# A change to a kernel

A Trainium2 kernel in Tile. Each change is traced through the code before it is run; then its result is given, and at the end why.

## The inputs

From the reference program:

~~~python
D_MODEL = 1024
BATCH = 1
SEQ = 128
DEPTH = 1
DEC_BATCH = 1
DEC_SEQ = 512
PAST_LEN = 256
GRID_W = 64
HEAD_DIM = 64
MIX_A = D_MODEL // 2
MIX_B = D_MODEL // 4
MIX_C = D_MODEL - MIX_A - MIX_B
N_HEADS_A = MIX_A // (2 * HEAD_DIM)
KEY_DIM_B = HEAD_DIM
VAL_DIM_B = HEAD_DIM
N_HEADS_B = MIX_B // VAL_DIM_B
N_HEADS_C = MIX_C // HEAD_DIM
N_KV_C = N_HEADS_C // 2
GQA_GROUP = N_HEADS_C // N_KV_C
D_FF = 4 * D_MODEL
Q_BLOCK = 128
CHUNK = 64
ROPE_THETA = 10000.0
ROPE_AXIS_PAIRS = HEAD_DIM // 4
ALPHA = (2 * DEPTH) ** 0.25
BETA = (8 * DEPTH) ** -0.25
LN_EPS = 1e-6
RMS_EPS = 1e-6
F_MIN = 1e-6
PROJ_SIZES = (MIX_A, MIX_A, MIX_A,
              N_HEADS_B * KEY_DIM_B, N_HEADS_B * KEY_DIM_B,
              N_HEADS_B * KEY_DIM_B,
              N_HEADS_B * VAL_DIM_B, N_HEADS_B * VAL_DIM_B,
              MIX_C, N_KV_C * HEAD_DIM, N_KV_C * HEAD_DIM)
N_IN = sum(PROJ_SIZES)
kernel_name = 'hybrid_diffusion_diffattn_hgrn2_gqa_step'
~~~

The reference program's inputs, by name, type and shape:

~~~text
x_prompt: float32 [1, 128, 1024]
x_sample: float32 [1, 512, 1024]
cache_a_k: float32 [1, 1, 256, 4, 2, 64]
cache_a_v: float32 [1, 1, 256, 4, 128]
cache_c_k: float32 [1, 1, 256, 2, 64]
cache_c_v: float32 [1, 1, 256, 2, 64]
state_b_fwd: float32 [1, 1, 4, 64, 64]
state_b_bwd: float32 [1, 1, 4, 64, 64]
c: float32 [1, 1024]
c_ctx: float32 [1024]
w_ada: float32 [1, 1024, 6144]
b_ada: float32 [1, 6144]
w_in: float32 [1, 1024, 3328]
w_out: float32 [1, 1024, 1024]
lam_q1: float32 [1, 64]
lam_k1: float32 [1, 64]
lam_q2: float32 [1, 64]
lam_k2: float32 [1, 64]
subln_g: float32 [1, 128]
lb_logits_fwd: float32 [1, 256]
lb_logits_bwd: float32 [1, 256]
gnorm_g: float32 [1, 64]
qnorm_g: float32 [1, 64]
knorm_g: float32 [1, 64]
ln1_g: float32 [1, 1024]
ln1_b: float32 [1, 1024]
ln2_g: float32 [1, 1024]
ln2_b: float32 [1, 1024]
w_ff1: float32 [1, 1024, 4096]
w_ff2: float32 [1, 4096, 1024]
~~~

## The kernel

This version passes the check below. Parts that the changes do not touch are left out, as marked.

~~~python
import itertools
import math
from contextlib import ExitStack
import numpy as np
import concourse.bass as bass
import concourse.tile as tile
from concourse import mybir
from concourse._compat import with_exitstack
F32 = mybir.dt.float32
F32R = mybir.dt.float32r
U8 = mybir.dt.uint8
AF = mybir.ActivationFunctionType
ALU = mybir.AluOpType
AX = mybir.AxisListType
PSUM = bass.MemoryType.PSUM
P = 128
D = 1024
NK = D // P
NTOK = 640
NT = NTOK // P
NLAT = 512
NPAST = 256
NKEY = NLAT + NPAST
NKC = NKEY // P
HD = 64
NHA = 4
NHB = 4
DFF = 4 * D
NF = DFF // P
HALF = NTOK // 2
ALPHA = 2.0 ** 0.25
LAM_INIT = 0.8 - 0.6 * math.exp(0.0)
EPS = 1e-6
F_MIN = 1e-6
LN_FLOOR = 1e-19
LAM_MAX = 1e24
X_FLOOR = -40.0
QSCALE = HD ** -0.5
CH = 64
NCH = NTOK // CH
LEVELS = (32, 16, 8)
GROUPS = ((0, 2), (2, 3))
GMAX = 3 * P
# ... lines 44 to 50 stand in the diff
COL_C = 2816
def f32(ap):
    return ap.bitcast(F32)
@with_exitstack
def hybrid_layer_kernel(ctx: ExitStack, tc: tile.TileContext, T):
    nc = tc.nc
# ... lines 57 to 63 stand in the diff
    sel = ctile("sel", [P, 2 * P], F32R)
    grows = ctile("grows", [P, D], F32R)
    eps = ctile("eps", [P, 1])
# ... lines 67 to 85 stand in the diff
            r0 = row0 + s * kper * P
            for c0, w in cols:
                nc.sync.dma_start(
                    rv[:, :, off : off + w],
                    src[r0 : r0 + kper * P, c0 : c0 + w].rearrange("(k p) n -> p k n", p=P),
                )
                off += w
            hv = hi.rearrange("p (k n) -> p k n", n=n)
            if swap:
                for k in range(kper):
                    h_, l_ = (v[:, k, 0:256].rearrange("p (h d c) -> p d h c", d=2, h=2) for v in (hv, lv))
                    split(h_, l_, rv[:, k, 0:256].rearrange("p (d h c) -> p d h c", d=2, h=2))
                if n > 256:
                    split(hv[:, :, 256:n], lv[:, :, 256:n], rv[:, :, 256:n])
            else:
                split(hi, lo, raw)
            for k in range(kper):
                out.append((hv[:, k, :], lv[:, k, :]))
        return out
    def mm3(ps, s, m, start, stop):
        PE.matmul(ps, s[0], m[0], start=start, stop=False)
        PE.matmul(ps, s[0], m[1], start=False, stop=False)
        PE.matmul(ps, s[1], m[0], start=False, stop=stop)
    def xcols(k, c0, n):
        return (xh[:, k, c0 : c0 + n], xl[:, k, c0 : c0 + n])
    cs = ctile("cs", [P, NK, MC])
    def ada_rows(r, ps, parts, bias=None):
        n = r.shape[1]
        for k in range(NK):
            g = k % 4 * MC
            PE.matmul(ps[g : g + MC, 0:n], cs[:, k, :], parts[k], start=(k < 4), stop=(k >= 4))
        if bias is None:
            A.copy(r, ps[:, 0:n])
        else:
            V.tensor_tensor(r, ps[:, 0:n], bias, op=ALU.add)
    masks = ctile("masks", [P, 4, CH], U8)
    sc1 = ctile("sc1", [P, NK, 2])
    sh1 = ctile("sh1", [P, NK, 2])
    sc2 = ctile("sc2", [P, NK, 2])
    sh2 = ctile("sh2", [P, NK, 2])
    colc = ctile("colc", [P, 37])
    selc = ctile("selc", [P, 2])
    lows = ctile("lows", [P, 1])
    big = ctx.enter_context(ExitStack())
    mixed_pool = big.enter_context(tc.tile_pool(name="mixp", bufs=1))
    mixed = mixed_pool.tile([P, NK, NTOK], F32, tag="mixed", name="mixed")
# ... lines 132 to 135 left out
    startps = ExitStack()
    NXT, NMISC, NADA = 1, 1, 1
    pp = startps.enter_context(tc.tile_pool(name="startps", bufs=1, space=PSUM, reuse_waits="tile"))
    with ExitStack() as sctx:
        sp = sctx.enter_context(tc.tile_pool(name="startsb", bufs=1, reuse_waits="tile"))
# ... lines 141 to 153 left out
        A.activation(sg, ps0[:, 0:16], AF.Exp, scale=-1.0)
# ... lines 155 to 160 left out
        V.tensor_tensor(selc, ident[:, 0:2], ident[:, 32:34], op=ALU.add)
        V.tensor_tensor(selc, selc, ident[:, 64:66], op=ALU.add)
        V.tensor_tensor(selc, selc, ident[:, 96:98], op=ALU.add)
        def ada_load(j):
            parts = []
            for s in range(2):
                raw = sp.tile([P, 4, 2, P], F32, tag="adar0", name=f"adaw{j}_{s}", bufs=12)
                for i, c0 in enumerate((D + j * P, j * P)):
                    nc.sync.dma_start(
                        raw[:, :, i, :],
                        T["w_ada"][s * 512 : (s + 1) * 512, c0 : c0 + P].rearrange("(k p) n -> p k n", p=P),
                    )
                parts += [raw[:, k].rearrange("p a b -> p (a b)") for k in range(4)]
            return parts
        def x_load(j):
            x_j = sp.tile([P, NT, P], F32, tag="x", name=f"x{j}", bufs=4)
            csl = slice(j * P, (j + 1) * P)
            nc.sync.dma_start(x_j[:, 0, :], T["x_prompt"][:, csl])
            nc.sync.dma_start(x_j[:, 1:NT, :], T["x_sample"][:, csl].rearrange("(t p) n -> p t n", p=P))
# ... lines 180 to 183 left out
        for j in range(ahead):
            ada_q.append(ada_load(j))
            x_q.append(x_load(j))
        acc = [pp.tile([P, 512], F32, tag=f"acc{i}", name=f"acc{i}") for i in range(5)]
        w01 = []
        def first_load(s):
            w01.extend(wslots(f"wfq{s}", T["w_in"], ((COL_FF, P), (COL_FB, P), (COL_QB, P)), 2, row0=s * 2 * P, nslot=1, swap=True))
        def first_gemm(j, cols):
            for i in cols:
                h, l = (w[:, i * P : (i + 1) * P] for w in w01[j])
                for st, mv, first, last in ((h, xh, True, False), (h, xl, False, False), (l, xh, False, True)):
                    PE.matmul(acc[i][:, 0:384], st, mv[:, j, 0:384], start=first and j == 0, stop=last and j == NK - 1)
                    PE.matmul(acc[3 + i // 2][:, i % 2 * 256 : i % 2 * 256 + 256], st, mv[:, j, 384:NTOK],
                              start=first and j == 0 and i != 1, stop=last and j == NK - 1 and i > 0,
                              skip_group_check=True)
        with tc.manual_schedule(engines={mybir.EngineType.PE}):
            for j in range(NK):
# ... lines 201 to 203 left out
                if j + ahead < NK:
                    ada_q.append(ada_load(j + ahead))
                    x_q.append(x_load(j + ahead))
# ... lines 207 to 221 left out
                r = sp.tile([P, 2 * P], F32, tag="adar", name=f"adar{j}", bufs=2)
                ada_rows(r, pp.tile([P, 512], F32, tag="ada", name=f"psada_s{j}", bufs=NADA), ada)
                px = pp.tile([P, 512], F32, tag="xt", name=f"psx{j}", bufs=NXT)
                for t in range(1, NT):
# ... lines 226 to 232 left out
                V.tensor_scalar(sc1[:, j, :], pm[:, P : P + 2], b1c[:, 8 + j : 9 + j], 1.0, op0=ALU.add, op1=ALU.add)
                V.tensor_scalar(sh1[:, j, :], pm[:, P + 2 : P + 4], b1c[:, j : j + 1], None, op0=ALU.add)
                xm = sp.tile([P, NTOK], F32, tag="xm", name=f"xm{j}", bufs=2)
                A.activation(xm[:, 0:P], pm[:, 0:P], AF.Identity, scale=sc1[:, j, 1:2], bias=sh1[:, j, 1:2])
                A.activation(xm[:, P:NTOK], px, AF.Identity, scale=sc1[:, j, 0:1], bias=sh1[:, j, 0:1])
                split(xh[:, j, :], xl[:, j, :], xm)
                if j >= LAG:
                    first_gemm(j - LAG, (1, 2))
            for j in range(NK - LAG, NK):
                first_gemm(j, range(3))
    p1 = big.enter_context(tc.tile_pool(name="p1", bufs=1, reuse_waits="tile"))
# ... lines 244 to 251 left out
    def b_tile(h):
        return mixed[:, 5, :] if h == 2 else p1t(("b_b0", "b_b1", "", "u3")[h], [P, NTOK], name=f"b_b{h}")
    bk, bb, bq = {}, {}, {}
    for i, kind in enumerate("bbq"):
        dst = b_tile(i) if kind == "b" else p1t("u4", [P, NTOK], name="b_q0")
        for sl, ps in ((slice(0, 384), acc[i][:, 0:384]), (slice(384, NTOK), acc[3 + i // 2][:, i % 2 * 256 : i % 2 * 256 + 256])):
            if kind == "b":
                V.tensor_scalar_max(dst[:, sl], ps, X_FLOOR)
            else:
                A.copy(dst[:, sl], ps)
# ... lines 262 to 265 left out
    startps.close()
    pps = big.enter_context(tc.tile_pool(name="p1ps", bufs=2, space=PSUM, reuse_waits="tile"))
    scanm = p1t("u11", [P, NTOK], name="scanm")
# ... lines 269 to 280 left out
    V.tensor_reduce(lows, id4[:, :, 1, :], axis=AX.XY, op=ALU.add, negate=True)
    selw = p1t("selw", [P, 2])
    V.tensor_reduce(selw, id4[:, :, :, 0:2].rearrange("p j b v -> p v j b"), axis=AX.XY, op=ALU.add)
    for v in range(2):
        V.tensor_scalar(sel[:, v * P : (v + 1) * P], ident, 0.0, selw[:, v : v + 1], op0=ALU.mult, op1=ALU.add)
# ... lines 286 to 288 left out
    def lam_():
        lamv = p1t("tmp", [P, 4, HD], bufs=3, name="lamv")
        for i, nm in enumerate(("lam_q1", "lam_k1", "lam_q2", "lam_k2")):
            nc.gpsimd.dma_start(lamv[:, i, :], T[nm].to_broadcast([P, HD]))
        lprod = p1t("tmp", [P, 2, HD], bufs=3, name="lprod")
        V.tensor_tensor(lprod, lamv[:, 0::2, :], lamv[:, 1::2, :], op=ALU.mult)
        V.tensor_reduce(lam[:, 0:2], lprod, axis=AX.X, op=ALU.add)
        A.activation(lam[:, 0:2], lam[:, 0:2], AF.Exp)
        V.tensor_tensor(lam[:, 2:3], lam[:, 0:1], lam[:, 1:2], op=ALU.subtract)
# ... lines 298 to 310 left out
    V.tensor_tensor(lbt[:, 0, :], colc[:, 17:21], colc[:, 17:21], op=ALU.subtract)
# ... lines 312 to 314 left out
    V.tensor_tensor(lbt[:, 3, :], lbt[:, 2, :], lbt[:, 2, :], op=ALU.subtract)
    V.tensor_scalar(lbt[:, 4, :], lbt[:, 3, :], -1.0, 1.0, op0=ALU.mult, op1=ALU.add)
    def fm_gemm(ps, wk, c0, a):
        sl = slice(a * HALF, (a + 1) * HALF)
        for k in range(NK):
            mm3(ps[:, 0:HALF], (wk[k][0][:, c0 : c0 + P], wk[k][1][:, c0 : c0 + P]), (xh[:, k, sl], xl[:, k, sl]),
                k == 0, k == NK - 1)
    def sigmoid_(t):
        A.activation(t, t, AF.Exp, scale=-1.0)
        A.activation(t, t, AF.Ln, bias=one)
        A.activation(t, t, AF.Exp, scale=-1.0)
    def gates(h):
        x = b = bb[h]
        k = mixed[:, 4, :] if h == 2 else p1t(("b_k0", "b_k1", "", "ao")[h], [P, NTOK], name=f"b_k{h}")
        sigmoid_(x)
        V.tensor_scalar(x, x, lbt[:, 4, h : h + 1], lbt[:, 3, h : h + 1], op0=ALU.mult, op1=ALU.add)
        V.tensor_scalar_max(x, x, F_MIN)
        V.tensor_scalar(k, x, -1.0, 1.0, op0=ALU.mult, op1=ALU.add)
        A.activation(x, x, AF.Ln)
        V.tensor_tensor_scan(b[0:HD], scanm[0:HD], x[0:HD], 0.0, op0=ALU.mult, op1=ALU.add)
        V.tensor_tensor_scan(b[HD:P, ::-1], scanm[HD:P], x[HD:P, ::-1], 0.0, op0=ALU.mult, op1=ALU.add)
        bk[h] = k
    def fm_half(name, wk, c0, a, evac):
        ps = ps_mm(f"ps{name}{a}")
# ... lines 339 to 353 left out
        V.tensor_tensor(q, q, t, op=ALU.mult)
    def tok_gemm(name, c0, dst, eng):
        wk = wslots(f"w{name}", T["w_in"], ((c0, 256),), 4)
# ... lines 357 to 371 left out
    for st in sts:
# ... lines 373 to 377 left out
    def b_scores(h):
# ... lines 379 to 381 left out
        src = bq[h // 2][(h % 2) * HD : (h % 2 + 1) * HD, :]
# ... lines 383 to 387 left out
        st = sts[h % 2]
# ... lines 389 to 398 left out
        V.tensor_tensor(qhat, qhat, q, op=ALU.mult)
        khts = []
        for p0, npair in GROUPS:
# ... lines 402 to 404 left out
            sl = slice(t0, t0 + n)
# ... lines 406 to 413 left out
            pt = ps_o(f"pskht{h}{p0}")
# ... lines 415 to 419 left out
            def blocks(dst, kt, qt, w, first, rows_=slice(0, P)):
                for i in range(n // w):
                    o = i * w % P
                    tc_ = slice(i * w, (i + 1) * w)
                    c0 = i * w // P * CH + i * w % CH
# ... lines 425 to 465 left out
    def b_state(h, parts):
        hc, att, qhat, dec, st, stn, khts = parts
# ... lines 468 to 487 left out
    def b_out(h, parts):
        hc, att, qhat, dec, st, stn, khts = parts
# ... lines 490 to 492 left out
        with tc.manual_schedule(engines={mybir.EngineType.PE}):
# ... lines 494 to 496 left out
            for c in range(NCH):
                PE.matmul(d(c), qhat[:, c * CH : (c + 1) * CH], st[:, c, :], start=False, stop=c >= NCH - 2,
                          skip_group_check=True)
# ... lines 500 to 502 left out
    def b_final():
# ... lines 504 to 511 left out
        A.activation(ss, ss, AF.Ln, scale=1.0 / HD, bias=eps)
        A.activation(ss, ss, AF.Exp, scale=-0.5)
# ... lines 514 to 517 left out
        V.tensor_tensor(sq, sq, g1, op=ALU.mult)
        V.tensor_tensor(o1, o1, sq, op=ALU.mult)
        for i in range(2):
            pt = ps_s(f"psbt{i}")
# ... lines 522 to 533 left out
        V.tensor_tensor(dst, dst, tmp, op=ALU.add)
# ... lines 535 to 542 left out
        g.src = (ck, cv)
# ... lines 544 to 548 left out
        for dst, src in zip((g.ck, g.cv), g.src):
# ... lines 550 to 563 left out
        for lo, n, srcs in ((0, NLAT, [z[:, g.kcol : g.kcol + P] for z in g.z[1:]]),
                            (NLAT, NPAST, [g.ck[:, 0, :], g.ck[:, 1, :]])):
# ... lines 566 to 572 left out
    def queries(g, pairs):
        if not hasattr(g, "q"):
            g.q = {}
        for j, (col, ms) in enumerate(pairs):
# ... lines 577 to 579 left out
            for hf, (tag, m) in enumerate(ms):
                qd = p1t(g.qtags[tag], [P, NLAT], F32R, name=f"q{g.name}{tag}")
                ql = p1t(g.ltags[tag], [P, NLAT], F32R, name=f"ql{g.name}{tag}")
                src = pq[hf * HD : (hf + 1) * HD, :]
# ... lines 584 to 587 left out
                V.scalar_tensor_tensor(ql[r], src, QSCALE, f32(qd[r]), op0=ALU.mult, op1=ALU.subtract)
                A.mul(qd[o], src, QSCALE)
                g.q[tag] = (qd, ql, m)
    def ctx_qk(g, qcols, kcol):
# ... lines 592 to 594 left out
        for i, c in enumerate(list(qcols) + [kcol]):
            PE.transpose(pc[:, i * P : (i + 1) * P], g.z[0][:, c : c + P], ident)
        A.mul(g.cqk[:, 0:n, :].rearrange("p a b -> p (a b)"), pc[:, 0 : n * P], QSCALE)
        A.copy(g.cqk[:, 2, :], pc[:, n * P : (n + 1) * P])
    def softmax_map(g, tag, t, sm, col, name):
        qd, ql, m = g.q[tag]
        ps = ps_s(f"pss{name}")
        qs = slice((t - 1) * P, t * P)
        for lo, n in ((0, 512), (512, 256)):
            PE.matmul(ps[:, lo : lo + n], qd[:, qs], g.k[m][:, lo : lo + n], start=True, stop=False)
            PE.matmul(ps[:, lo : lo + n], ql[:, qs], g.k[m][:, lo : lo + n], start=False, stop=True)
        nm = p1t("a_nm", [P, 1], bufs=4, name=f"nm{name}")
        V.tensor_reduce(nm, ps[:, 0:NKEY], axis=AX.X, op=ALU.max, negate=True)
        pr = p1t(f"u{next(p_count) % 3}", [P, NKEY], name=f"p{name}")
        A.activation(pr, ps[:, 0:NKEY], AF.Exp, bias=nm, accum_out=sm[:, col : col + 1])
        return pr
    def transpose_p(pr, name):
        tags = ("u4", "u5", "a_vh", "a_vl") if name[0] == "C" else ("u4", "u5")
        pT = p1t(tags[next(pt_count) % len(tags)], [P, NKC, P], name=f"pT{name}")
        for s in range(2):
            pt = ps_o(f"pst{name}{s}")
            for c in range(3):
                PE.transpose(pt[:, c * P : (c + 1) * P], pr[:, (3 * s + c) * P : (3 * s + c + 1) * P], ident)
            dst = pT[:, 3 * s : 3 * s + 3, :].rearrange("p c t -> p (c t)")
            if s:
                V.tensor_copy(dst, pt[:, 0:384])
            else:
                A.copy(dst, pt[:, 0:384])
        return pT
    def av(po, g, pT, c0, n):
        for c in range(NKC):
            PE.matmul(po, pT[:, c, :], vals(g, c, c0, n), start=(c == 0), stop=(c == NKC - 1))
    pt_count = itertools.count()
    p_count = itertools.count()
    def a_gemm(h):
# ... lines 630 to 632 left out
        wk = wslots(f"wa{h}", T["w_in"], [(c + h * P, P) for c in (COL_QA, COL_KA, COL_VA)], 2)
        def tile_(t):
            ps = ps_mm(f"psA{h}{t}")
            for k in range(NK):
                mm3(ps[:, 0:384], xcols(k, t * P, P), wk[k], k == 0, k == NK - 1)
            if t == 0:
                z = z_tile(g, t)
                A.copy(z[:, 0:384], ps[:, 0:384])
                nc.gpsimd.dma_start(T["new_a_k"][:, h * P : (h + 1) * P], z[:, P : 2 * P])
                nc.gpsimd.dma_start(T["new_a_v"][:, h * P : (h + 1) * P], z[:, 2 * P : 3 * P])
            else:
                z = z_tile(g, t)
                rope(z[:, 0:256], ps[:, 0:256], z[:, 256:512], t - 1, 4)
                A.copy(z[:, 256:384], ps[:, 256:384])
            g.z.append(z)
        g.tiles = [lambda t=t: tile_(t) for t in range(NT)]
        return g
    def a_squares(g, t):
        sq = p1t("b_kht", [P, GMAX], bufs=2, name=f"sq{g.name}{t}")
        A.activation(sq[:, 0:P], g.o[:, t, :], AF.Square, accum_out=g.ss[:, t : t + 1])
    def a_norm(g, h):
        A.activation(g.ss, g.ss, AF.Ln, scale=1.0 / P, bias=epsA)
        A.activation(g.ss, g.ss, AF.Exp, scale=-0.5)
        for lo, hi in ((0, 1), (1, NT)):
            po = ps_o(f"psao{h}{lo}")
            for t in range(lo, hi):
                V.tensor_scalar(g.o[:, t, :], g.o[:, t, :], g.ss[:, t : t + 1], None, op0=ALU.mult)
                PE.transpose(po[:, (t - lo) * P : (t - lo + 1) * P], g.o[:, t, :], ident)
            A.mul(mixed[:, blk[h], lo * P : hi * P], po[:, 0 : (hi - lo) * P], subc)
    def a_ctx(g, h):
        ps = ps_s(f"pscs{h}").rearrange("p (m k) -> p m k", m=2)
        for m in range(2):
            r = slice(m * HD, (m + 1) * HD)
            PE.matmul(ps[:, m, 0:P], g.cqk[r, 0, :], g.cqk[r, 2, :], start=True, stop=True)
        nm = p1t("a_cnm", [P, 2], bufs=2, name=f"cnm{h}")
        sm = p1t("a_csm", [P, 2], bufs=2, name=f"csm{h}")
        V.tensor_reduce(nm, ps[:, :, 0:P], axis=AX.X, op=ALU.max, negate=True)
        pr = p1t("tmp", [P, GMAX], bufs=3, name=f"cp{h}")
        for m in range(2):
            A.activation(pr[:, m * P : (m + 1) * P], ps[:, m, 0:P], AF.Exp, bias=nm[:, m : m + 1],
                         accum_out=sm[:, m : m + 1])
        V.reciprocal(sm, sm)
        V.tensor_tensor(sm, sm, cvec, op=ALU.mult)
        V.tensor_scalar(pr[:, P : 2 * P], pr[:, P : 2 * P], sm[:, 1:2], None, op0=ALU.mult)
        V.scalar_tensor_tensor(pr[:, 0:P], pr[:, 0:P], sm[:, 0:1], pr[:, P : 2 * P], op0=ALU.mult, op1=ALU.add)
        pt = ps_o(f"psct{h}")
        PE.transpose(pt[:, 0:P], pr[:, 0:P], ident)
        A.copy(pr[:, 2 * P : 3 * P], pt[:, 0:P])
# ... lines 681 to 684 left out
    def a_prep(g, h):
        queries(g, [(0, ((2 * (h % 2), 0), (2 * (h % 2) + 1, 1)))])
        keys(g)
        g.o = p1t(("ao", "ao2")[h % 2], [P, NT, P], name=f"ao{h}")
        g.ss = p1t("ass", [P, NT], bufs=2, name=f"ass{h}")
        g.rs = {}
    def a_unit(g, h, t):
        nm = f"A{h}{t}"
        def s1():
            sm = p1t("a_sm", [P, 2], bufs=3, name=f"sm{nm}")
            pr = [softmax_map(g, 2 * (h % 2) + m, t, sm, m, f"{nm}{m}") for m in range(2)]
            rs = p1t("a_rs", [P, 3], bufs=4, name=f"rs{nm}")
            V.reciprocal(rs[:, 0:2], sm)
            V.scalar_tensor_tensor(rs[:, 2:3], sm[:, 0:1], lam[:, 7:8], rs[:, 1:2], op0=ALU.mult, op1=ALU.mult)
            V.scalar_tensor_tensor(pr[0], pr[1], rs[:, 2:3], pr[0], op0=ALU.mult, op1=ALU.add)
            g.rs[t] = rs
            return pr[0]
        def s3(pT):
            po = ps_o(f"psav{nm}")
# ... lines 704 to 706 left out
            if t == NT - 1:
                a_norm(g, h)
        return s1, s3, nm
    def pipeline(units, pre, post):
        prs, pts = {}, {}
        for n in range(len(units) + 2):
            for f in pre.get(n, ()):
                f()
            if n < len(units):
                prs[n] = units[n][0]()
            m = n - 1
            if 0 <= m < len(units):
                pts[m] = transpose_p(prs.pop(m), units[m][2])
            m = n - 2
            if 0 <= m < len(units):
                units[m][1](pts.pop(m))
            for f in post.get(n, ()):
                f()
    def c_gemm():
# ... lines 726 to 728 left out
        wk = wslots("wc", T["w_in"], ((COL_C, 512),), 2)
        def tile_(t):
            ps = ps_mm(f"psC{t}")
            for k in range(NK):
                mm3(ps, xcols(k, t * P, P), wk[k], k == 0, k == NK - 1)
            sq = p1t("tmp", [P, GMAX], bufs=3, name=f"csq{t}")
            ss = p1t("c_ss", [P, 6], bufs=2, name=f"css{t}")
            A.activation(sq, ps[:, 0:384], AF.Square)
            V.tensor_reduce(ss, sq.rearrange("p (g v) -> p g v", v=HD), axis=AX.X, op=ALU.add)
            A.activation(ss, ss, AF.Ln, scale=1.0 / HD, bias=eps)
            A.activation(ss, ss, AF.Exp, scale=-0.5)
# ... lines 740 to 748 left out
            for lo, n, gg in ((0, 4, qng), (256, 2, kng)):
                zz = zn[:, lo : lo + n * HD].rearrange("p (g v) -> p g v", v=HD)
                V.tensor_tensor(zz, zz, gg.rearrange("p (o v) -> p o v", o=1).to_broadcast([P, n, HD]), op=ALU.mult)
            if t == 0:
                A.copy(z[:, 384:512], ps[:, 384:512])
                nc.gpsimd.dma_start(T["new_c_k"], z[:, 256:384])
                nc.gpsimd.dma_start(T["new_c_v"], z[:, 384:512])
            else:
                rt = p1t("tmp", [P, GMAX], bufs=3, name=f"rt{t}")
                rope(z[:, 0:384], zn, rt, t - 1, 6)
                A.copy(z[:, 384:512], ps[:, 384:512])
            g.z.append(z)
        g.tiles = [lambda t=t: tile_(t) for t in range(NT)]
        return g
    def c_ctx(g):
        ps = ps_s("psccs").rearrange("p (n k) -> p n k", n=2)
        for j in range(4):
            n = j // 2
            r = slice(n * HD, (n + 1) * HD)
            PE.matmul(ps[:, n, (j % 2) * P : (j % 2 + 1) * P], g.cqs[j][r, :], g.cqk[r, 2, :], start=True, stop=True)
        nm = p1t("c_cnm", [P, 4])
        sm = p1t("c_csm", [P, 4])
        V.tensor_reduce(nm.rearrange("p (n m) -> p n m", n=2), ps[:, :, 0:256].rearrange("p n (m k) -> p n m k", m=2), axis=AX.X, op=ALU.max, negate=True)
        pr = p1t("b_xs", [P, 512], name="cpC")
        for j in range(4):
            A.activation(pr[:, j * P : (j + 1) * P], ps[:, j // 2, (j % 2) * P : (j % 2 + 1) * P], AF.Exp, bias=nm[:, j : j + 1],
# ... lines 775 to 778 left out
        pt = ps_o("pscct")
        for j in range(4):
            PE.transpose(pt[:, j * P : (j + 1) * P], pr[:, j * P : (j + 1) * P], ident)
        A.copy(pr, pt)
        po = ps_o("pscco")
        for j in range(4):
            v0 = g.vcol + (j // 2) * HD
            r = slice(j % 2 * HD, (j % 2 + 1) * HD)
            PE.matmul(po[r, j // 2 * P : (j // 2 + 1) * P], g.z[0][:, v0 : v0 + HD], pr[:, j * P : (j + 1) * P],
                      start=True, stop=True)
        A.copy(mixed[:, 6:8, 0:P], po[:, 0:256].rearrange("p (i n) -> p i n", i=2))
    def c_ctx_qk(g):
# ... lines 791 to 793 left out
        for i, c in enumerate((0, P, 256)):
            PE.transpose(pc[:, i * P : (i + 1) * P], g.z[0][:, c : c + P], ident)
        A.copy(g.cqk[:, 2, :], pc[:, 256:384])
# ... lines 797 to 804 left out
    def c_unit(g, t, j):
        nm = f"C{t}{j}"
        def s1():
            sm = p1t("c_sm", [P, 1], bufs=3, name=f"sm{nm}")
            pr = softmax_map(g, j, t, sm, 0, nm)
# ... lines 810 to 812 left out
        def s3(pT):
# ... lines 814 to 818 left out
            n = j // 2
            for c in range(NKC):
                v = vals(g, c, n * HD, HD)
                for r, w in ((slice(0, HD), g.pT), (slice(HD, P), pT)):
                    PE.matmul(g.po[r, n * P : (n + 1) * P], v, w[:, c, :], start=(c == 0), stop=(c == NKC - 1))
            if j == 3:
                A.copy(mixed[:, 6:8, t * P : (t + 1) * P], g.po[:, 0:256].rearrange("p (i n) -> p i n", i=2))
        return s1, s3, nm
    brow = const.tile([P, 2 * P], F32, tag="brow", name="brow")
    G.memset(brow, 0.0)
    def ada_part(c0, ps, r, bias=None):
        parts = []
        for s, tag in enumerate(("wh", "wl")):
            raw = wp.tile([P, 4, 256], F32, tag=tag, name=f"wad{c0}_{s}", bufs=NWS)
            nc.sync.dma_start(raw, T["w_ada"][s * 512 : (s + 1) * 512, c0 : c0 + 256].rearrange("(k p) n -> p k n", p=P))
            parts += [raw[:, k, :] for k in range(4)]
        ada_rows(r, ps, parts, bias)
    def ada_cols(c0, dst, k0, bias, r):
        pm = ps_mm(f"psada{c0}")
        ada_part(c0, pm, r)
        pm = pm[:, 256:260]
        for i in range(2):
# ... lines 841 to 850 stand in the diff
    gr, parts, tok, wks = {}, {}, {}, {}
    def scores(h):
        parts[h] = b_scores(h)
    def load(name):
        if name == "q1":
            wks[name] = wslots("wq1", T["w_in"], ((COL_QB + P, P),), 8)
        elif name == "fb2":
            wks[name] = wslots("wfb2", T["w_in"], ((COL_FF + P, P), (COL_FB + P, P)), 4, swap=True)
        elif name == "ib":
            tok[name] = tok_gemm("ib", COL_IB, ib, A.copy)
        elif name == "gb":
            tok[name] = tok_gemm("gb", COL_IB + 256, gb, A.copy)
        else:
            gr[0] = a_gemm(0)
    def start(h):
        gr[h] = a_gemm(h) if h < NHA else c_gemm()
    def tiles(h, *ts):
        for t in ts:
            gr[h].tiles[t]()
    def prep(h):
        cache(gr[h])
        if h < NHA:
# ... lines 873 to 882 left out
    def ada(i, tag):
        r = p1t(tag, [P, 2 * P], name=f"ada{i}")
        if i < 8:
            c, dst, bias = ((3, sh2, 21), (4, sc2, 29))[i // 4]
            ada_cols(c * D + i % 4 * 256, dst, i % 4 * 2, bias, r)
        else:
            gate_part(2 * D + i % 4 * 256, ps_mm, r, i % 4)
# ... lines 890 to 904 left out
    b_state(0, parts[0])
# ... lines 906 to 912 left out
    b_out(0, parts[0])
    tok["gb"](4)
    b_state(1, parts[1])
# ... lines 916 to 919 left out
    b_out(1, parts[1])
# ... lines 921 to 930 left out
    b_state(2, parts[2])
# ... lines 932 to 935 left out
    b_state(3, parts[3])
    lam_()
    gr[0].tiles[4]()
    b_out(2, parts[2])
    prep(0)
    prep_ctx(0)
    nu = NT - 1
    units = [None] * (NHA * nu + 4 * nu)
    pre, post = {}, {}
    for h in range(NHA):
        for t in range(1, NT):
            n = h * nu + t - 1
            pre.setdefault(n, []).append(lambda n=n, h=h, t=t: units.__setitem__(n, a_unit(gr[h], h, t)))
    def put(n, *fs):
        post.setdefault(n, []).extend(fs)
    put(0, lambda: b_out(3, parts[3]))
# ... lines 952 to 983 left out
    put(14, lambda: prep(4))
    put(16, lambda: queries(gr[NHA], [(P, ((2, 1), (3, 1)))]))
    put(18, lambda: prep_ctx(4))
    put(19, lambda: ada(11, "b_k0"))
    put(20, lambda: ada(8, "b_k0"))
    for t in range(1, NT):
        for j in range(4):
            n = NHA * nu + (t - 1) * 4 + j
            pre.setdefault(n, []).append(lambda n=n, t=t, j=j: units.__setitem__(n, c_unit(gr[NHA], t, j)))
    pipeline(units, pre, post)
    a2 = ctile("a2", [P, NK, 2])
    b2 = ctile("b2", [P, NK, 2])
    for v in range(2):
        V.tensor_tensor(a2[:, :, v], sc2[:, :, v], colc[:, 0:8], op=ALU.mult)
        V.tensor_tensor(b2[:, :, v], sc2[:, :, v], colc[:, 8:16], op=ALU.mult)
    V.tensor_tensor(b2, b2, sh2, op=ALU.add)
    for lo, n in ((0, 384), (384, 256)):
        for k in range(NK):
            split(xh[:, k, lo : lo + n], xl[:, k, lo : lo + n], mixed[:, blk[k], lo : lo + n])
    big.close()
    xnp = ctx.enter_context(tc.tile_pool(name="xnp", bufs=1, reuse_waits="tile"))
# ... lines 1005 to 1017 stand in the diff
            row = rowp.tile([P, 512], F32, tag=f"row{v}", name=f"{name}{n}{v}")
            pm = ps_f(f"psab{name}{n}{v}")
            PE.matmul(pm, sel[:, v * P : (v + 1) * P], grows[:, n * 512 : (n + 1) * 512], start=True, stop=True)
            A.copy(row, pm)
            out.append(row)
        return out
    def small(tag, shape, name, bufs=2):
        return rowp.tile(shape, F32, tag=tag, name=name, bufs=bufs)
    def residual(t, n, ps, grow, alpha):
        sl = slice(n * 512, (n + 1) * 512)
        g = grow[1 if t == 0 else 0]
        tmp = small("t2k", [P, 512], f"rt{alpha}{t}{n}", 3)
        V.tensor_tensor(tmp, ps, g, op=ALU.mult)
        if alpha is None:
            V.tensor_tensor(xn[:, t, sl], xn[:, t, sl], tmp, op=ALU.add)
        else:
            V.scalar_tensor_tensor(xn[:, t, sl], xn[:, t, sl], alpha, tmp, op0=ALU.mult, op1=ALU.add)
    stats = {}
    def half_stats(t, n, tagn):
        if n == 0:
            stats[t] = rowp.tile([P, 2, 6], F32, tag=f"bs{t}", name=f"bs{tagn}{t}")
        V.bn_stats(stats[t][:, n, :], xn[:, t, n * 512 : (n + 1) * 512])
    def mean_rstd(t, tagn):
        mv = small("mv", [P, 3], f"mv{tagn}{t}")
        V.bn_aggr(mv[:, 0:2], stats[t])
        A.activation(mv[:, 1:2], mv[:, 1:2], AF.Ln, bias=eps)
        A.activation(mv[:, 1:2], mv[:, 1:2], AF.Exp, scale=-0.5)
        V.tensor_scalar(mv[:, 2:3], mv[:, 0:1], -1.0, None, op0=ALU.mult)
        return mv[:, 2:3], mv[:, 1:2]
    def normalize(t):
        nmu, rstd = mean_rstd(t, "a")
        V.tensor_tensor(nmu, nmu, rstd, op=ALU.mult)
# ... lines 1050 to 1072 stand in the diff
            residual(t, n, ps, g1r, ALPHA)
            half_stats(t, n, "a")
            if n == 1:
# ... lines 1076 to 1151 stand in the diff
                nmu, rstd = mean_rstd(t, "b")
                for q in range(2):
                    sl = slice(q * 512, (q + 1) * 512)
                    V.scalar_tensor_tensor(xn[:, t, sl], xn[:, t, sl], nmu, l2[0][q], op0=ALU.add, op1=ALU.mult)
                for q in range(2):
                    sl = slice(q * 512, (q + 1) * 512)
                    V.scalar_tensor_tensor(xn[:, t, sl], xn[:, t, sl], rstd, l2[1][q], op0=ALU.mult, op1=ALU.add)
                    dst = T["y_prompt"] if t == 0 else T["y_sample"][(t - 1) * P : t * P, :]
                    nc.sync.dma_start(dst[:, sl], xn[:, t, sl])
_SHAPES = {
    "x_prompt": (128, 1024), "x_sample": (512, 1024),
    "cache_a_k": (256, 512), "cache_a_v": (256, 512), "cache_c_k": (256, 128), "cache_c_v": (256, 128),
    "state_b_fwd": (4, 64, 64), "state_b_bwd": (4, 64, 64), "c": (8, 128), "c_ctx": (8, 128),
    "w_ada": (1024, 6144), "b_ada": (1, 6144), "w_in": (1024, 3328), "w_out": (1024, 1024),
    "lam_q1": (1, 64), "lam_k1": (1, 64), "lam_q2": (1, 64), "lam_k2": (1, 64), "subln_g": (1, 128),
    "lb_logits_fwd": (4, 64), "lb_logits_bwd": (4, 64), "gnorm_g": (1, 64), "qnorm_g": (1, 64),
    "knorm_g": (1, 64), "ln1_g": (1, 1024), "ln1_b": (1, 1024), "ln2_g": (1, 1024), "ln2_b": (1, 1024),
    "w_ff1": (1024, 4096), "w_ff2": (4096, 1024),
}
_OUTS = [
    ("y_prompt", (128, 1024), (1, 128, 1024)), ("y_sample", (512, 1024), (1, 512, 1024)),
    ("new_a_k", (128, 512), (1, 1, 128, 4, 2, 64)), ("new_a_v", (128, 512), (1, 1, 128, 4, 128)),
# ... lines 1174 to 1176 left out
def _constants():
# ... lines 1178 to 1192 left out
    scanm = np.ones((P, NTOK), f)
# ... lines 1194 to 1196 left out
def kernel(**inputs):
# ... lines 1198 to 1201 left out
    def add(name, a):
# ... lines 1203 to 1205 left out
    for name, shape in _SHAPES.items():
        add(name, np.asarray(inputs[name]).reshape(shape))
    add("b_ada8", np.asarray(inputs["b_ada"]).reshape(48, 128))
    add("ln1_g8", np.asarray(inputs["ln1_g"]).reshape(8, 128))
    add("ln1_b8", np.asarray(inputs["ln1_b"]).reshape(8, 128))
    for name, a in _constants().items():
        add(name, a)
    for name, shape, _ in _OUTS:
# ... lines 1214 to 1217 left out
    return tuple(r.results[0][f"out_{name}"].reshape(full) for name, _, full in _OUTS)
~~~

## The check

Each version is built for the chip and then run in the instruction-level simulator with its race detector on. The run must end, and the outputs must be finite and agree with the reference within bounds. A version can fail by a data race, a semaphore race, a deadlock, NaN or inf, wrong values, a read of memory that it has not written, or a refusal by the build. The simulator fills memory that was never written with NaN and refuses most reads of bytes that still belong to an earlier tile. Tile gives a tile its slot at its first write; tiles of one tag take their slots in the order in which the code first writes them, while other ready work may be reordered; a deadlock over slots is found when the kernel is built.

## Change 1, to the kernel above

~~~diff
--- before.py
+++ after.py
@@ -44,7 +44,6 @@
 MC = 32
 NWS = 5
 NWR = 2
-GC = 6
 WPOS = (0, 1, 3, 5)
 COL_QA, COL_KA, COL_VA = 0, 512, 1024
 COL_QB, COL_FF, COL_FB, COL_IB = 1536, 1792, 2048, 2304
@@ -57,7 +56,9 @@
     V, A, G, PE = nc.vector, nc.scalar, nc.gpsimd, nc.tensor
     A.preload_act_table_set("natural_log_exp_and_others")
     const = ctx.enter_context(tc.tile_pool(name="const", bufs=1))
-    wp = ctx.enter_context(tc.tile_pool(name="wp", bufs=NWS))
+    right = ctx.enter_context(ExitStack())
+    wp = right.enter_context(tc.tile_pool(name="wp", bufs=NWS, side="right"))
+    xp = right.enter_context(tc.tile_pool(name="xp", bufs=1, side="right"))
     def ctile(name, shape, dtype=F32):
         return const.tile(shape, dtype, tag=name, name=name)
     ident = ctile("ident", [P, P])
@@ -67,19 +68,19 @@
     one = ctile("one", [P, 1])
     G.memset(eps, EPS)
     G.memset(one, 1.0)
-    xh = ctile("xh", [P, NK, NTOK], F32R)
-    xl = ctile("xl", [P, NK, NTOK], F32R)
+    xh = xp.tile([P, NK, NTOK], F32R, tag="xh", name="xh")
+    xl = xp.tile([P, NK, NTOK], F32R, tag="xl", name="xl")
     def split(hi, lo, src):
         A.copy(hi, src)
         V.tensor_tensor(lo, src, f32(hi), op=ALU.subtract)
-    def wslots(name, src, cols, kper, row0=0, nslot=None, swap=False):
+    def wslots(name, src, cols, kper, row0=0, nslot=None, swap=False, pool=wp):
         n = sum(w for _, w in cols)
         nslot = nslot or NK // kper
         out = []
         for s in range(nslot):
-            raw = wp.tile([P, kper * n], F32, tag="wr", name=f"{name}_r{s}", bufs=NWR)
-            lo = wp.tile([P, kper * n], F32R, tag="wl", name=f"{name}_l{s}", bufs=NWS)
-            hi = wp.tile([P, kper * n], F32R, tag="wh", name=f"{name}_h{s}", bufs=NWS)
+            raw = pool.tile([P, kper * n], F32, tag="wr", name=f"{name}_r{s}", bufs=NWR)
+            lo = pool.tile([P, kper * n], F32R, tag="wl", name=f"{name}_l{s}", bufs=NWS)
+            hi = pool.tile([P, kper * n], F32R, tag="wh", name=f"{name}_h{s}", bufs=NWS)
             lv = lo.rearrange("p (k n) -> p k n", n=n)
             rv = raw.rearrange("p (k n) -> p k n", n=n)
             off = 0
@@ -841,10 +842,13 @@
             PE.matmul(pm[:, 2 * i : 2 * i + 2], r[:, i * P : (i + 1) * P], selc, start=True, stop=True)
         for i in range(2):
             V.tensor_scalar(dst[:, k0 + i, :], pm[:, 2 * i : 2 * i + 2], colc[:, bias + k0 + i : bias + k0 + i + 1], None, op0=ALU.add)
-    def gate_part(c0, getps, r, i):
+    def gate_part(c0, getps, r, i, parts=None, ps=None):
         for p in (0, 16):
             nc.gpsimd.dma_start(brow[p : p + 2, :], T["b_ada"][:, c0 : c0 + 256].to_broadcast([2, 256]))
-        ada_part(c0, getps(f"psadag{c0}"), r, brow)
+        if parts is None:
+            ada_part(c0, getps(f"psadag{c0}"), r, brow)
+        else:
+            ada_rows(r, ps, parts, brow)
         g = grows[:, i * 256 : (i + 1) * 256]
         A.copy(g, r)
         V.scalar_tensor_tensor(g, f32(g), lows, r, op0=ALU.mult, op1=ALU.add)
@@ -1005,13 +1009,25 @@
     xn = xnp.tile([P, NT, D], F32, tag="xn", name="xn")
     for t in range(NT):
         nc.gpsimd.dma_start(xn[:, t, :], T["x_prompt"] if t == 0 else T["x_sample"][(t - 1) * P : t * P, :])
-    hp = ctx.enter_context(tc.tile_pool(name="hidp", bufs=NF, reuse_waits="tile"))
-    fps = ctx.enter_context(tc.tile_pool(name="ffps", bufs=8, space=PSUM, reuse_waits="tile"))
+    rowp = ctx.enter_context(tc.tile_pool(name="rowp", bufs=1, reuse_waits="tile"))
+    stp = ctx.enter_context(tc.tile_pool(name="stp", bufs=2, reuse_waits="tile"))
+    dram = ctx.enter_context(tc.tile_pool(name="hdram", bufs=1, space=bass.MemoryType.DRAM))
+    stens = ctx.enter_context(ExitStack())
+    sps = stens.enter_context(tc.tile_pool(name="stens", bufs=1, reuse_waits="tile"))
+    psums = ctx.enter_context(ExitStack())
+    fps = [psums.enter_context(tc.tile_pool(name="outps", bufs=8, space=PSUM, reuse_waits="tile"))]
     def ps_f(name):
-        return fps.tile([P, 512], F32, tag="f", name=name)
-    def htile(name):
-        return hp.tile([P, NTOK], F32, tag="hid", name=name)
-    rowp = ctx.enter_context(tc.tile_pool(name="rowp", bufs=1, reuse_waits="tile"))
+        return fps[0].tile([P, 512], F32, tag="f", name=name)
+    sums = {}
+    def parts(pool, *names):
+        for n in names:
+            sums[n] = [pool.tile([P, 4, HALF], F32R, tag=f"{n}{p}", name=f"{n}{p}") for p in "hl"]
+    parts(sps, "a11", "a12", "s2", "s1", "a22")
+    rawp = ExitStack()
+    raws = rawp.enter_context(tc.tile_pool(name="quads", bufs=1, reuse_waits="tile"))
+    raws = {(i, j): raws.tile([P, 4, HALF], F32, tag=f"q{i}{j}", name=f"q{i}{j}") for i in range(2) for j in range(2)}
+    def st_tile(name):
+        return stp.tile([P, 2, NTOK], F32, tag="st", name=name)
     def gate_rows(name, n):
         out = []
         for v in range(2):
@@ -1050,23 +1066,38 @@
         A.activation(xn[:, t, :], xn[:, t, :], AF.Identity, scale=rstd, bias=nmu)
     def to_h2(t):
         v = 1 if t == 0 else 0
+        parts = ((0, 64, 0, 256), (64, 64, 1, 0)) if t == 2 else ((0, P, t // 3, t * P - t // 3 * HALF),)
         for q in range(2):
             pt = ps_f(f"psh{t}{q}")
             for k in range(4):
                 kk = q * 4 + k
                 PE.transpose(pt[:, k * P : (k + 1) * P], xn[:, t, kk * P : (kk + 1) * P], ident)
-            h2 = small("t2k", [P, 4, P], f"h2{t}{q}", 3)
             for k in range(4):
                 kk = q * 4 + k
-                A.activation(h2[:, k, :], pt[:, k * P : (k + 1) * P], AF.Identity,
-                             scale=a2[:, kk, v : v + 1], bias=b2[:, kk, v : v + 1])
-            ksl = slice(q * 4, (q + 1) * 4)
-            split(xh[:, ksl, t * P : (t + 1) * P], xl[:, ksl, t * P : (t + 1) * P], h2)
-    torder = (0, 1, 2, 3, 4)
+                for o, n, th, c0 in parts:
+                    A.activation(raws[th, q][:, k, c0 : c0 + n], pt[:, k * P + o : k * P + o + n], AF.Identity,
+                                 scale=a2[:, kk, v : v + 1], bias=b2[:, kk, v : v + 1])
+    def split_sum(n, src, cols=slice(0, HALF)):
+        split(sums[n][0][:, :, cols], sums[n][1][:, :, cols], src[:, :, cols])
+    def first_sums(s1, s2, *span):
+        c = slice(*span)
+        V.tensor_tensor(s1[:, :, c], raws[1, 0][:, :, c], raws[1, 1][:, :, c], op=ALU.add)
+        V.tensor_tensor(s2[:, :, c], s1[:, :, c], raws[0, 0][:, :, c], op=ALU.subtract)
+        split_sum("s2", s2, c)
+        split_sum("s1", s1, c)
+        split_sum("a22", raws[1, 1], c)
+    def last_sums(s2):
+        s3 = st_tile("s3r").rearrange("p a b -> p (a b)").rearrange("p (k n) -> p k n", n=HALF)
+        V.tensor_tensor(s3, raws[0, 0], raws[1, 0], op=ALU.subtract)
+        V.tensor_tensor(s2, raws[0, 1], s2, op=ALU.subtract)
+        rawp.close()
+        parts(stens.enter_context(tc.tile_pool(name="stens2", bufs=1, reuse_waits="tile")), "s3", "s4")
+        split_sum("s3", s3)
+        split_sum("s4", s2)
     for n in range(2):
         g1r = gate_rows("g1", n)
         wk = wslots(f"wo{n}", T["w_out"], ((n * 512, 512),), 2)
-        for t in torder:
+        for t in range(NT):
             ps = ps_f(f"pswo{n}{t}")
             for k in range(NK):
                 mm3(ps, xcols(k, t * P, P), wk[k], k == 0, k == NK - 1)
@@ -1076,76 +1107,192 @@
                 normalize(t)
                 if 0 < t < 4:
                     to_h2(t - 1)
-    def row_halves(nm):
+    for n, q in (("a11", (0, 0)), ("a12", (0, 1))):
+        split_sum(n, raws[q])
+    psums.close()
+    right.close()
+    fps[0] = psums.enter_context(tc.tile_pool(name="ffps", bufs=2, space=PSUM, reuse_waits="tile"))
+    mid = ExitStack()
+    fw = mid.enter_context(tc.tile_pool(name="fw", bufs=1, side="right", reuse_waits="tile"))
+    def l_rows(nm, get):
         out = []
         for q in range(2):
-            r = htile(f"{nm}{q}")[:, 0:512]
+            r = get(f"{nm}{q}")
             nc.gpsimd.dma_start(r, T[nm][:, q * 512 : (q + 1) * 512].to_broadcast([P, 512]))
             out.append(r)
         return out
-    l1 = [row_halves("ln1_g"), row_halves("ln1_b")]
+    NU = NF // 2
+    hid = {}
+    def weights(u):
+        r = fw.tile([P, 2, 4, 2, P], F32, tag="fr", name=f"wf_r{u}", bufs=2)
+        for i in range(2):
+            nc.sync.dma_start(
+                r[:, i].rearrange("p k c n -> p k (c n)"),
+                T["w_ff1"][i * 512 : (i + 1) * 512, u * 256 : (u + 1) * 256].rearrange("(k p) n -> p k n", p=P),
+            )
+        t = fw.tile([P, 4, 4, P], F32, tag="ft", name=f"wf_t{u}")
+        w = {}
+        for tag, names, src in (("f1", ("b11",), r[:, 0:1, :, 0, :]), ("f2", ("b21", "b22"), r[:, 1].rearrange("p k c n -> p c k n")),
+                                ("f3", ("t1", "t3", "t2", "t4"), t)):
+            if tag == "f3":
+                V.tensor_tensor(t[:, 0:2], r[:, :, :, 1, :], r[:, 0].rearrange("p k c n -> p c k n"), op=ALU.subtract)
+                V.tensor_tensor(t[:, 2], r[:, 1, :, 1, :], t[:, 0], op=ALU.subtract)
+                V.tensor_tensor(t[:, 3], r[:, 1, :, 0, :], t[:, 2], op=ALU.subtract)
+            hi, lo = (fw.tile([P, len(names), 4, P], F32R, tag=f"{tag}{p}", name=f"w{tag}{p}{u}", bufs=2) for p in "hl")
+            split(hi, lo, src)
+            w.update((n, (hi[:, i], lo[:, i])) for i, n in enumerate(names))
+        return w
+    class Unit:
+        pass
+    units = {}
+    def unit(u, w):
+        g = Unit()
+        g.w = w
+        g.ps = {b: fps[0].tile([P, 512], F32, tag=b, name=f"ps{b}{u}") for b in "xyz"}
+        return g
+    def prod(u, b, sn, wn, start):
+        g = units[u]
+        ps = g.ps[b][:, 0:HALF]
+        sh, sl = sums[sn]
+        wh, wl = g.w[wn]
+        for k in range(4):
+            for i, (a_, b_) in enumerate(((wh, sh), (wh, sl), (wl, sh))):
+                PE.matmul(ps, a_[:, k, :], b_[:, k, :], start=start and k == 0 and i == 0, stop=k == 3 and i == 2,
+                          skip_group_check=True)
+    def keep(u, i):
+        t = fw.tile([P, HALF], F32, tag="fs", name=f"hs{u}{i}", bufs=4)
+        A.copy(t, units[u].ps["x"][:, 0:HALF])
+        return t
+    def relu2(v, src, on_act):
+        if on_act:
+            A.activation(v, src, AF.Relu)
+            A.activation(v, v, AF.Square)
+        else:
+            V.scalar_tensor_tensor(v, src, 0.0, src, op0=ALU.max, op1=ALU.mult)
+    def out_sum(u, b, kept, j, th, on_act):
+        g = units[u]
+        v = g.h[:, j, th * HALF : (th + 1) * HALF]
+        V.tensor_tensor(v, g.ps[b][:, 0:HALF], kept, op=ALU.add)
+        relu2(v, v, on_act)
+    def m1(u):
+        prod(u, "x", "a11", "b11", True)
+        units[u].s1 = keep(u, 1)
+    def m2(u):
+        prod(u, "y", "a12", "b21", True)
+    def first_out(u):
+        units[u].h = st_tile(f"hid{u}")
+        out_sum(u, "y", units[u].s1, 0, 0, False)
+    def m6(u):
+        prod(u, "x", "s2", "t2", False)
+        units[u].s2 = keep(u, 2)
+    def m5(u):
+        prod(u, "z", "s1", "t1", True)
+    def m7(u):
+        prod(u, "x", "s3", "t3", False)
+        out_sum(u, "z", keep(u, 3), 1, 1, False)
+    def m4(u):
+        prod(u, "x", "a22", "t4", False)
+        relu2(units[u].h[:, 0, HALF:NTOK], units[u].ps["x"][:, 0:HALF], True)
+        store(u, 0)
+    def m3(u):
+        prod(u, "z", "s4", "b22", False)
+        out_sum(u, "z", units[u].s2, 1, 0, True)
+        store(u, 1)
+    parked = {}
+    def store(u, j):
+        i = 2 * u + j
+        t = units[u].h[:, j, :]
+        if i < NF - 4:
+            parked[i] = dram.tile([P, NTOK], F32, tag=f"hd{i}", name=f"hd{i}")
+            nc.gpsimd.dma_start(parked[i], t)
+        else:
+            hid[i] = t
+    def gate2(i):
+        r = fw.tile([P, 2, 4, 2, P], F32, tag="fr", name=f"wad2{i}", bufs=2).rearrange("p i k c n -> p i k (c n)")
+        c0 = 5 * D + i * 256
+        for h in range(2):
+            nc.sync.dma_start(r[:, h], T["w_ada"][h * 512 : (h + 1) * 512, c0 : c0 + 256].rearrange("(k p) n -> p k n", p=P))
+        gate_part(c0, None, small("t2k", [P, 512], f"adar2{i}", 3)[:, 0:256], i, [r[:, h, k] for h in range(2) for k in range(4)],
+                  fps[0].tile([P, 512], F32, tag="f", name=f"psadag2{i}"))
+    s1r, s2r = (st_tile(n).rearrange("p a b -> p (a b)").rearrange("p (k n) -> p k n", n=HALF) for n in ("s1r", "s2r"))
+    with tc.manual_schedule(engines={mybir.EngineType.PE}):
+        to_h2(3)
+        first_sums(s1r, s2r, 0, 192)
+        unit_weights = [weights(0), weights(1)]
+        for u in range(2):
+            units[u] = unit(u, unit_weights[u])
+        m1(0)
+        m2(0)
+        m1(1)
+        to_h2(4)
+        first_sums(s1r, s2r, 192, HALF)
+        last_sums(s2r)
+        m2(1)
+        for u in range(2):
+            first_out(u)
+            m6(u)
+            m5(u)
+        for u in range(2):
+            m7(u)
+            m4(u)
+            m3(u)
+        for u in range(2, NU):
+            units[u] = unit(u, weights(u))
+            m1(u)
+            if u > 2:
+                m4(u - 1)
+                m3(u - 1)
+            m2(u)
+            first_out(u)
+            m6(u)
+            m5(u)
+            m7(u)
+            if 8 <= u < 12:
+                gate2(u - 8)
+        m4(NU - 1)
+        m3(NU - 1)
+    psums.close()
+    mid.close()
+    stens.close()
+    fps[0] = ctx.enter_context(tc.tile_pool(name="endps", bufs=8, space=PSUM, reuse_waits="tile"))
+    hp = ctx.enter_context(tc.tile_pool(name="hidp", bufs=NF - 4, reuse_waits="tile"))
+    gp = ctx.enter_context(tc.tile_pool(name="gp", bufs=8, side="right", reuse_waits="tile"))
+    wp = ctx.enter_context(tc.tile_pool(name="wp2", bufs=NWS, side="right", reuse_waits="tile"))
+    l1 = [l_rows(nm, lambda name: hp.tile([P, NTOK], F32, tag="hid", name=name)[:, 0:512]) for nm in ("ln1_g", "ln1_b")]
     for q in range(2):
         for i in range(2):
             A.mul(l1[i][q], l1[i][q], ALPHA)
-    hid = []
-    def ff1_unit(i, a, wk, j):
-        ps = ps_f(f"psf{i}{a}")
-        for k in range(NK):
-            h, l = wk[k][0][:, j * P : (j + 1) * P], wk[k][1][:, j * P : (j + 1) * P]
-            sl = slice(a * HALF, (a + 1) * HALF)
-            PE.matmul(ps[:, 0:HALF], h, xh[:, k, sl], start=(k == 0), stop=False)
-            PE.matmul(ps[:, 0:HALF], h, xl[:, k, sl], start=False, stop=False)
-            PE.matmul(ps[:, 0:HALF], l, xh[:, k, sl], start=False, stop=(k == NK - 1))
-        hs = hid[i][:, a * HALF : (a + 1) * HALF]
-        A.activation(hs, ps[:, 0:HALF], AF.Relu)
-        V.tensor_tensor(hs, hs, ps[:, 0:HALF], op=ALU.mult)
-    wff = {}
-    for c in range(NF // 2):
-        wff[c] = wslots(f"wf{c}", T["w_ff1"], ((c * 256, 256),), 4)
-        for j in range(2):
-            hid.append(htile(f"hid{2 * c + j}"))
-        if c < 2:
-            for j in range(2):
-                ff1_unit(2 * c + j, 0, wff[c], j)
-                if c == 0:
-                    to_h2(NT - 2 + j)
-            if c == 1:
-                for i in range(4):
-                    ff1_unit(i, 1, wff[i // 2], i % 2)
-        else:
-            for j in range(2):
-                for a in range(2):
-                    ff1_unit(2 * c + j, a, wff[c], j)
-        if 2 <= c < 2 + NT:
-            t = c - 2
-            for q in range(2):
-                sl = slice(q * 512, (q + 1) * 512)
-                V.tensor_tensor(xn[:, t, sl], xn[:, t, sl], l1[0][q], op=ALU.mult)
-                V.tensor_tensor(xn[:, t, sl], xn[:, t, sl], l1[1][q], op=ALU.add)
-        if GC <= c < GC + 4:
-            gate_part(5 * D + (c - GC) * 256, ps_f, small("t2k", [P, 512], f"adar{c}", 3)[:, 0:256], c - GC)
+    for t in range(NT):
+        for q in range(2):
+            sl = slice(q * 512, (q + 1) * 512)
+            V.tensor_tensor(xn[:, t, sl], xn[:, t, sl], l1[0][q], op=ALU.mult)
+            V.tensor_tensor(xn[:, t, sl], xn[:, t, sl], l1[1][q], op=ALU.add)
+    order = [NF - 4, NF - 3] + list(range(NF - 4)) + [NF - 2, NF - 1]
+    for i in range(NF - 4):
+        hid[i] = hp.tile([P, NTOK], F32, tag="hid", name=f"hidb{i}")
+        nc.gpsimd.dma_start(hid[i], parked[i])
     for n in range(2):
         acc = [ps_f(f"psy{n}{t}") for t in range(NT)]
         last = NF - 8
-        wall = []
-        for s in range(NF // 2):
-            wk = wslots(f"wg{n}_{s}", T["w_ff2"], ((n * 512, 512),), 2, row0=s * 256, nslot=1)
-            for j in range(2):
-                i = 2 * s + j
-                hh, hl = xh[:, i % 8, :], xl[:, i % 8, :]
-                split(hh, hl, hid[i])
-                wall.append(wk[j])
-                if i < last:
-                    for t in range(NT):
-                        ts_ = slice(t * P, (t + 1) * P)
-                        mm3(acc[t], (hh[:, ts_], hl[:, ts_]), wk[j], i == 0, False)
+        wall, hall = [], []
+        for m, i in enumerate(order):
+            if i % 2 == 0:
+                wk = wslots(f"wg{n}_{i}", T["w_ff2"], ((n * 512, 512),), 2, row0=i * P, nslot=1, pool=wp)
+            hh, hl = (gp.tile([P, NTOK], F32R, tag=f"g{p}", name=f"g{p}{n}{i}") for p in "hl")
+            split(hh, hl, hid[i])
+            wall.append(wk[i % 2])
+            hall.append((hh, hl))
+            if m < last:
+                for t in range(NT):
+                    ts_ = slice(t * P, (t + 1) * P)
+                    mm3(acc[t], (hh[:, ts_], hl[:, ts_]), wk[i % 2], m == 0, False)
         g2r = gate_rows("g2", n)
         if n == 1:
-            l2 = [row_halves("ln2_g"), row_halves("ln2_b")]
+            l2 = [l_rows(nm, lambda name: hp.tile([P, NTOK], F32, tag="hid", name=name)[:, 0:512]) for nm in ("ln2_g", "ln2_b")]
         for t in range(NT):
             ts_ = slice(t * P, (t + 1) * P)
-            for i in range(last, NF):
-                mm3(acc[t], (xh[:, i % 8, ts_], xl[:, i % 8, ts_]), wall[i], False, i == NF - 1)
+            for m in range(last, NF):
+                mm3(acc[t], (hall[m][0][:, ts_], hall[m][1][:, ts_]), wall[m], False, m == NF - 1)
             residual(t, n, acc[t], g2r, None)
             half_stats(t, n, "b")
             if n == 1:
~~~

### Trace

1. Hunks in order.
- `GC` goes. `wp` and a new `xp` (`xh`, `xl`) sit in `right` with `side="right"`.
- `wslots` takes `pool=wp`.
- `gate_part` takes ready-made `parts` and `ps`.
- New pools: `stp` (tag `st`, 2 slots), `hdram`, `stens`, `quads`, `outps`. A function is named `parts`.
- `to_h2` writes four fp32 quadrants. `split_sum`, `first_sums` and `last_sums` form operand sums.
- FF1 becomes seven products per 256 columns, in PSUM tags x, y, z of 2 banks. 28 hidden tiles are parked in DRAM.
- FF2 runs in `order`, with pools `hidp` (28), `gp` (8) and `wp2`.

2. Names. Does `def parts` break earlier uses of the dict `parts`? `lambda: b_out(3, parts[3])` runs inside `pipeline(...)`, before the def executes. Inside `to_h2`, `parts` is local. `raws` is a pool while the comprehension runs and a dict afterwards. The default `pool=wp` binds the first pool; the FF2 calls pass `pool=wp` after the rebinding. `ada_part` is not reached later, because `gate2` passes `parts`. The name `psx0` recurs, but the passing code also reuses `adar6` and `adar7` (start loop and `adar{c}` with GC=6), so a repeated tile name builds. Closed.

3. Space during the output projection, bytes per partition, with small tiles padded to 32.
- const: ident 512, sel 1024, grows 4096, eps and one 64, cs 1024, masks 256, sc/sh 256, colc 160, selc and lows 64, brow 1024, a2/b2 128 = 8608.
- xn 20480. rowp: rows 4096, t2k 6144, bs 320, mv 64 = 10624. stp 10240. stens 10 x 5120 = 51200. quads 20480.
- wp 12 x 4096 = 49152. xh and xl 40960.
- Total 211744. The Trainium skill's SBUF page gives 224 minus 16 KiB, 212992. The margin is about 1,200; unprinted const tiles could only matter beyond that.

4. Space in FF1. fw: fr 16384, ft 8192, f1 8192, f2 16384, f3 32768, fs 5120 = 87040. The left side with quads is 121632. The sum is 208672, about 4,200 under. In FF2: 49952 + 28 x 2560 (71680) + 16 x 2560 (40960) + 49152 = 211744 again. It fits on the printed tiles.

5. Pool nesting. Left: const, xnp, rowp, stp, stens, quads. `rawp.close()` pops quads, the top, and stens2 goes on. `right.close()` empties the right side before fw opens; `mid.close()` precedes gp and wp2. PSUM: `outps` 8 banks closed, `ffps` 4 tags x 2 = 8, closed, `endps` 8. Each side closes last in, first out.

6. Quadrant coverage. t=0: half 0, columns 0-127. t=1: 128-255. t=2: 256-319 of half 0 and 0-63 of half 1. t=3: t//3=1, 384-320=64, so 64-191. t=4: 192-319. The projection loop calls `to_h2` for 0, 1, 2; then `split_sum` of a11 and a12 reads full half-0 tiles. `to_h2(3)` precedes `first_sums(..., 0, 192)`, and `to_h2(4)` precedes `(192, HALF)`. Every column is written before it is read.

7. Are quads read after `rawp.close()`? Before it, `last_sums` computes s3 and rewrites s2 from raws; a22 was split in `first_sums`. After it only `s3` and `s2` in `st` tiles are read. Closed by the order of those lines.

8. Algebra. s1=A21+A22, s2=s1-A11, s3=A11-A21, s4=A12-s2. In `weights`, `t[:, 0:2]` takes (B12, B22) minus (B11, B12), giving T1 and T3; `t[:, 2]`=B22-T1=T2; `t[:, 3]`=B21-T2. Names ("t1","t3","t2","t4") match the indices.
- x holds P1; then +s2T2=U2; then +s3T3=U3; then +A22(B21-T2)=C21, stored at j=0, second half.
- y + P1 = C11 at j=0, first half.
- z=s1T1; z+U3=C22 at j=1, second half. Then z+=s4B22, and +U2=C12 at j=1, first half.

`out_sum(u, "z", keep(u, 3), ...)` in `m7` reads z before `m3` adds to it. All four blocks are right.

9. PSUM bits. Does `start=False` after a stopped group accumulate? The skill's PSUM page says a later matmul without the first flag adds where the bit is set, `last_mm` has no effect, and a synchronised read in the middle of a group is allowed. Each of x, y, z has its own 2 KiB bank, so no other start clears its bits. The first product has start only at k=0, i=0. `skip_group_check=True` is given. `out_sum` has one PSUM input and one SBUF input; `relu2` takes PSUM twice only with `on_act` true, on ScalarE, one operand each time. Legal.

10. `st` slots, two. s1r, s2r; s3r takes s1r's slot after the second `first_sums`; hid0 takes s2r's after split s4, hid1 takes s3r's. hid2 at u=2 needs unit 0 stored, done before the loop. At u=3 `m4(2)`, `m3(2)` precede `first_out(3)`, which needs unit 1. At u=15 unit 13 has been stored. Units 14 and 15 stay, and are exactly hid 28-31, the `else` branch of `store`. No cycle.

11. Other slots. `weights(u)` needs unit u-2's f1/f2/f3 slots; unit u-2 ended in iteration u-1. fs has 4: the first four are s1(0), s1(1), s2(0), s2(1); the fifth, keep(0,3), takes the slot freed by `first_out(0)`. At u=3 the two later keeps follow `m3(2)`. At u=15 the pattern is the same. ft has one slot and is released by the f3 split. Tag f: each psh tile is evacuated by ScalarE without any later PE work, so the fixed PE order does not close a loop.

12. `gate2`, u=8..11. r is [P, i, k, 256]; eight slices [P,256] match `ada_rows`. Groups k and k+4 share a quadrant, k=0..3 starting each one; the zero region is bank x quadrant, so they do not disturb each other. grows still holds g1 values until then, and g1 was last read in the projection.

13. Parking. Each DRAM tile `hd{i}` has its own tag, is written by one DMA for i<28 and read by `hidb{i}`, 28 names, all filled by `store`. Both go through tracked tiles, so the load waits on the store's completion.

14. hidp, 28 slots: 4 l1 tiles, 28 hidb, 4 l2. hidb24-27 wait for the l1 multiplies and adds, issued before. l2 takes the slots of hidb0-3, last read in the n=1 splits, before the l2 lines.

15. FF2. order = 28, 29, 0..27, 30, 31. A weight pair loads at even i with `row0=i*P`, and `wk[i % 2]` picks the row block. m<24 multiplies at once. m=24..31 keep 8 gp tiles (8 slots) and 4 weight pairs (5 slots). Start at m==0, stop at m==31. Every index occurs once. The acc tiles use 5 banks and gate rows two of the rest. Closed.

16. Operand forms. `t[:, 0:2]` minus a "p c k n" view has three free dims; the passing `swap` split uses three as well. The FF1 product matmuls are 128x128 by 320 with fp32r on both sides.

17. Weighing. No fault was found. The riskiest new access is stens2's s3/s4 over the closed quads, closed by all raws reads preceding `rawp.close()` and the pool's release waits. The remaining doubt is the margin of about 1,200 bytes and the pool closing inside the manual schedule. The forecast is a pass.

Verdict before the run: it passes the check (chance of passing: 80 in 100).

### Result

The version passed the check. It also gave the right result on a Trainium2 chip.

## Why change 1 passed

A near version deadlocked:

~~~text
DeadlockException: Deadlock detected!
Tile wf2h2_5912 (needed by I-5914, InstTensorCopy from kernel.py::74) is waiting for a slot of tag 'f2h' of pool 'fw' (bufs=2); all of that tag's slots are held by wf2h0_5619, wf2h1_5638.
Tile wf_r4_6123 (needed by I-6124, InstDMACopy from kernel.py::1129) is waiting for a slot of tag 'fr' of pool 'fw' (bufs=2); all of that tag's slots are held by wf_r2_5904, wf_r3_5997.
Tile s3r_5725 (needed by I-5726, InstTensorTensor from kernel.py::1091) is waiting for a slot of tag 'st' of pool 'stp' (bufs=2); all of that tag's slots are held by hid0_5652, s2r_5582.
[cut]
~~~

From that version to this one:

~~~diff
--- before.py
+++ after.py
@@ -1150,5 +1150,4 @@
         g.w = w
         g.ps = {b: fps[0].tile([P, 512], F32, tag=b, name=f"ps{b}{u}") for b in "xyz"}
-        g.h = st_tile(f"hid{u}")
         return g
     def prod(u, b, sn, wn, start):
@@ -1181,4 +1180,6 @@
     def m2(u):
         prod(u, "y", "a12", "b21", True)
+    def first_out(u):
+        units[u].h = st_tile(f"hid{u}")
         out_sum(u, "y", units[u].s1, 0, 0, False)
     def m6(u):
@@ -1229,4 +1230,5 @@
         m2(1)
         for u in range(2):
+            first_out(u)
             m6(u)
             m5(u)
@@ -1242,4 +1244,5 @@
                 m3(u - 1)
             m2(u)
+            first_out(u)
             m6(u)
             m5(u)
~~~

The tight spot is tag `st` with two slots. Its tiles are first written in the order s1r, s2r, s3r, hid0, hid1. `first_out(u)` stands after `last_sums(s2r)`, so hid0 is first written once s3r has its slot. s3r takes s1r's slot, and hid0 and hid1 take the two slots that `split_sum("s3", s3)` and `split_sum("s4", s2)` release.

In the near version `out_sum(u, "y", units[u].s1, 0, 0, False)` stood in `m2`. `m2(0)` runs before `last_sums`, so hid0 came third and s3r fourth. The message shows this: s3r_5725 waits for `st`, held by hid0_5652 and s2r_5582.

Neither holder could leave. hid0 is released after `m4(0)` and `m3(0)`, whose order follows `m7(0)`, and these need the s3 and s4 sums. s2r is last read by the s4 split. That split writes memory that the closed quads held, and s3r's subtraction reads those quads. Both releases wait for s3r.

The waits for `f2h` and `fr` are likely consequences: units 0 and 1 cannot finish, so their `f2h` slots stay held, and units 2 and 3 in turn keep the `fr` slots.

The deciding rule, a slot at first write and first writes of one tag in code order, comes from the check's description. The message names the holders. The build found the deadlock, so no program reached a chip.

The trace in hindsight. Step 10 decided it: it lists s3r before hid0, with "s3r takes s1r's slot after the second `first_sums`", the order the near version broke, though it does not say what placing hid0 earlier would do. Its claim that hid0 takes s2r's slot and hid1 takes s3r's is not supported: the s3 split, the last reader of s3r, stands before the s4 split, so in code order s3r's slot comes free first. Either assignment is free of a cycle.

Step 9 is false in "`relu2` takes PSUM twice only with `on_act` true". With `on_act` true, `m4` reads PSUM once and the Square reads `v`; the branch that names `src` twice gets SBUF.

The totals 211744 and 208672 recount correctly. The pass settles the margin of about 1,200 bytes and the pool closing inside the manual schedule.

To carry over. When a change rotates different kinds of tiles through one small tag, list their first writes in code order and check that each new tile's slot can be freed without work that needs a tile later in that list.
